# A change to a kernel

A Trainium2 kernel in raw Bass. Each change is traced through the code before it is run; then its result is given, and at the end why.

## The inputs

From the reference program:

~~~python
D_MODEL = 1024
BATCH = 1
SEQ = 1024
DEPTH = 1
DEC_BATCH = 1
DEC_SEQ = 32
PAST_LEN = 256
CHUNK = 64
HEAD_DIM = 64
N_HEADS_FOX = D_MODEL // (2 * HEAD_DIM)
N_HEADS_SWA = D_MODEL // (2 * HEAD_DIM)
N_KV_SWA = 2
GQA_GROUP = N_HEADS_SWA // N_KV_SWA
WINDOW = 128
WIN_CHUNKS = WINDOW // CHUNK
BAND = (WIN_CHUNKS + 1) * CHUNK
Q_BLOCK = 128
NUM_BUCKETS = 32
MAX_DISTANCE = 128
D_FOX = N_HEADS_FOX * HEAD_DIM
D_SWA_Q = N_HEADS_SWA * HEAD_DIM
D_SWA_KV = N_KV_SWA * HEAD_DIM
D_MIX = D_FOX + D_SWA_Q
N_IN = 3 * D_FOX + N_HEADS_FOX + D_SWA_Q + 2 * D_SWA_KV
SPLIT_POINTS = (D_FOX, 2 * D_FOX, 3 * D_FOX, 3 * D_FOX + N_HEADS_FOX,
                3 * D_FOX + N_HEADS_FOX + D_SWA_Q,
                3 * D_FOX + N_HEADS_FOX + D_SWA_Q + D_SWA_KV)
D_FF = -(-8 * D_MODEL // (3 * 256)) * 256
ATTN_SCALE = HEAD_DIM ** -0.5
RMS_EPS = 1e-6
FORGET_BIAS_MEAN = 2.0
NEG_INF = -1e30
kernel_name = "hymba_fox_swa_streaming_step"
_drawn_inputs = setup_inputs
def setup_inputs(seed: int = 0) -> dict:
    key = jax.random.key(seed)
    ks = jax.random.split(key, 20)
    nrm = lambda k, shape, scale: jax.random.normal(k, shape, jnp.float32) * scale
    swa_len = min(WINDOW, PAST_LEN)
    return {
        "x_prompt": nrm(ks[0], (BATCH, SEQ, D_MODEL), 1.0),
        "x_sample": nrm(ks[1], (DEC_BATCH, DEC_SEQ, D_MODEL), 1.0),
        "cache_fox_k": nrm(ks[2], (DEPTH, DEC_BATCH, PAST_LEN, N_HEADS_FOX, HEAD_DIM), 1.0),
        "cache_fox_v": nrm(ks[3], (DEPTH, DEC_BATCH, PAST_LEN, N_HEADS_FOX, HEAD_DIM), 1.0),
        "cache_fox_logf": jax.nn.log_sigmoid(FORGET_BIAS_MEAN + nrm(ks[4], (DEPTH, DEC_BATCH, PAST_LEN, N_HEADS_FOX), 1.0)),
        "cache_swa_k": nrm(ks[5], (DEPTH, DEC_BATCH, swa_len, N_KV_SWA, HEAD_DIM), 1.0),
        "cache_swa_v": nrm(ks[6], (DEPTH, DEC_BATCH, swa_len, N_KV_SWA, HEAD_DIM), 1.0),
        "rel_bias": nrm(ks[7], (NUM_BUCKETS, N_HEADS_SWA), 0.5),
        "g_attn": 1.0 + nrm(ks[8], (DEPTH, D_MODEL), 0.02),
        "w_in": nrm(ks[9], (DEPTH, D_MODEL, N_IN), D_MODEL ** -0.5),
        "b_forget": FORGET_BIAS_MEAN + nrm(ks[10], (DEPTH, N_HEADS_FOX), 0.1),
        "sinks": nrm(ks[11], (DEPTH, N_HEADS_SWA), 0.5),
        "g_out_a": 1.0 + nrm(ks[12], (DEPTH, D_FOX), 0.02),
        "g_out_b": 1.0 + nrm(ks[13], (DEPTH, D_SWA_Q), 0.02),
        "w_out": nrm(ks[14], (DEPTH, D_MIX, D_MODEL), D_MIX ** -0.5),
        "g_ffn": 1.0 + nrm(ks[15], (DEPTH, D_MODEL), 0.02),
        "w_gate": nrm(ks[16], (DEPTH, D_MODEL, D_FF), D_MODEL ** -0.5),
        "w_up": nrm(ks[17], (DEPTH, D_MODEL, D_FF), D_MODEL ** -0.5),
        "w_down": nrm(ks[18], (DEPTH, D_FF, D_MODEL), D_FF ** -0.5),
        "g_final": 1.0 + nrm(ks[19], (D_MODEL,), 0.02),
    }
def setup_inputs(seed=0):
    import zlib
    import numpy as np
    out = dict(_drawn_inputs(seed))
    spreads = {}
    factors = {'sinks': 8.0, 'g_out_a': 5.353, 'g_out_b': 5.293, 'g_ffn': 5.109, 'g_final': 2.833}
    for name, (base, spread) in spreads.items():
        noise = np.random.default_rng([zlib.crc32(name.encode()), seed]).standard_normal(out[name].shape)
        drawn = base * np.exp(spread * noise) if base else spread * noise
        out[name] = __import__('jax').numpy.asarray(drawn.astype(out[name].dtype))
    for name, factor in factors.items():
        out[name] = (out[name] * factor).astype(out[name].dtype)
    return out
~~~

## The kernel

This version passes the check below. Parts that the changes do not touch are left out, as marked.

~~~python
import numpy as np
from contextlib import ExitStack
import concourse.bass as bass
from concourse import mybir
F32 = mybir.dt.float32
F32R = mybir.dt.float32r
BF16 = mybir.dt.bfloat16
ALU = mybir.AluOpType
ACT = mybir.ActivationFunctionType
P = 128
D = 1024
KB = D // P
# ... lines 13 to 21 left out
FF = 2816
FFQ = FF // (2 * P)
# ... lines 24 to 36 left out
W_SK, W_SV, W_SQ = 0, 1, 2
# ... lines 38 to 43 left out
WU = [(half, t) for half in range(2) for t in range(TILES)]
NWU = len(WU)
# ... lines 46 to 51 left out
WB0 = [sum(len(w_blocks(t)) for _, t in WU[:u]) for u in range(NWU + 1)]
FCH = ((0, 512), (512, 512), (SEQ, DEC))
# ... lines 54 to 63 left out
FU = make_fox()
NFU = len(FU)
NX = PAIRS * NFU
# ... lines 67 to 71 left out
LEAD = 9
def seg_at(v):
    k = v + LEAD
    return (k // NFU, k % NFU) if 0 <= k < PAIRS * NFU and k % NFU < NSEG else None
# ... lines 76 to 81 left out
FILL_W = {s: n for s, n in enumerate((5, 5, 5, 5, 6, 6, 6, 5, 5, 5, 5, 5, 5, 5, 5, 6, 6, 6, 6, 6))}
FILL_X = {v: 5 for v in range(-LEAD, 0)}
FILL_X.update(enumerate((3, 2, 3, 2, 3, 3, 3, 3, 3, 2, 3, 2, 3, 2, 2)))
for _i in range(1, PAIRS - 1):
    FILL_X.update((NFU * _i + _j, _n) for _j, _n in enumerate((5, 5, 5, 6, 6, 5, 4, 4, 4, 4, 4, 5, 5, 5, 5)))
def make_schedule():
    at, tasks, held, done = {}, [], [], {}
    fill = [0]
    def add(place, kind, *args):
        at.setdefault(place, []).append((kind, args))
    def task(place, kind, *args):
        n = len(tasks)
        tasks.append((kind, args))
        b = 1 - held[-1][1][-1] if held else 0
        held.append((("task", n), (b,)))
        add(place, "task", n)
    def minima(place, kind, *args):
        held.append(((kind, *args), (0, 1)))
        add(place, kind, *args)
    def project(place, steps):
        while steps and fill[0] < 8 * 3 * NW:
            x, k = divmod(fill[0], 8)
            n = min(steps, 8 - k)
            add(place, "fill", x, k, k + n)
            fill[0] += n
            steps -= n
            if k + n == 8:
                done[x] = place
    project(("pre", 0), 8)
    project(("pre", 1), 16)
    project(("pre", 2), 8)
    for t in (7, 8):
        task(("pre", 2), "sk", t)
    project(("pre", 2), 16)
    task(("pre", 2), "ck")
    project(("pre", 2), 24)
    for a in ((0, 4), (4, 4), (8, 1)):
        task(("pre", 3), "sv", *a)
    project(("pre", 3), 8)
    minima(("pre", 3), "mw", 0)
    project(("pre", 3), 8)
    for tbl in range(2):
        for kv in range(2):
            task(("pre", 3), "bias", tbl, kv)
    project(("pre", 3), 8)
    task(("pre", 3), "amw", 0)
# ... lines 128 to 190 stand in the diff
BANK_OF, BEFORE = {}, {}
for _k, (_item, _banks) in enumerate(HELD):
    BANK_OF[_item] = _banks[0]
    BEFORE[_item] = [next((p for p, bs in reversed(HELD[:_k]) if b in bs), None) for b in _banks]
BY_ACT = ("sk", "ck", "sv", "bias", "amw", "amx", "fk", "fc", "fv")
BY_DVE = ("ck", "sv", "negc", "otw", "otx", "fc", "fv")
def act_done(n):
    return sum(kind in BY_ACT for kind, _ in TASKS[:n + 1])
def dve_done(n):
    return sum(kind in BY_DVE for kind, _ in TASKS[:n + 1])
def bank_free(item):
    waits = []
    for p in BEFORE[item]:
        if p is None:
# ... lines 205 to 207 left out
        elif p[0] == "mx":
# ... lines 209 to 217 left out
STORES = [n for n, (kind, a) in enumerate(TASKS) if kind in ("sk", "fk", "fv") or (kind == "sv" and a[0] >= 4)]
def plan(*place):
    return PLAN.get(place, [])
# ... lines 221 to 230 left out
OUT_SPLITS = NX - NFU + 1
def build(nc, x_p, x_s, ck_fox, cv_fox, cl_fox, ck_swa, cv_swa, rel_bias, g_attn, w_in, b_forget, sinks,
# ... lines 233 to 246 left out
    with ExitStack() as ctx:
# ... lines 248 to 377 left out
        def score_bank(v):
            return 0 if v > NX - NFU and v % 2 == 0 else 2
        def scores_free(v):
            return v - 1 if v > NX - NFU + 1 else v
# ... lines 382 to 385 left out
        def window(w):
            u = next(n for n in range(NWU) if WB0[n + 1] > w)
# ... lines 388 to 394 left out
        def at_ffn(q, x):
            if x >= 4:
                return (SPLIT_FFN + 8 + 6 * q if not isinstance(q, int) or q < FFQ - 1 else SPLIT_FFN + 64) + x - 4 + 1
# ... lines 398 to 401 left out
        def _(pe):
# ... lines 403 to 412 left out
            def turn_values(b, t0, n):
                for x in range(n):
                    t, m = t0 + x, rows_of(t0 + x)
# ... lines 416 to 427 left out
            def task(n):
                kind, a = TASKS[n]
                b = 4 + BANK_OF["task", n]
                for name, value in bank_free(("task", n)):
# ... lines 432 to 441 left out
                elif kind in ("fk", "fv"):
                    i, t0, count = a
                    w = w_fox(i, 0 if kind == "fk" else 2)
                    pe.wait_ge(S["pr_act"], 3 * w + chunk_of(t0 + count - 1) + 1)
                    mm = turn_values(b, t0, count)
                elif kind == "fc":
# ... lines 448 to 460 left out
                elif kind == "amw":
# ... lines 462 to 465 left out
                elif kind == "amx":
# ... lines 467 to 471 left out
                elif kind == "otw":
# ... lines 473 to 505 left out
            def window_scores(w):
# ... lines 507 to 512 left out
                for part, (keys, queries) in enumerate(((ks_hi, qw_hi), (ks_hi, qw_lo), (ks_lo, qw_hi))):
                    for kv in range(2):
                        hs = slice(kv * HD, (kv + 1) * HD)
                        pe.matmul(ps[0:rows, 2 + kv, 0:2 * m].rearrange("p (x q) -> p x q", x=2),
                                  keys[hs, k0:k0 + rows], queries[half][hs, :, q], start=(part == 0), stop=False)
                pe.wait_ge(S["ev_act"], act_done(T_OF["amw", u]))
# ... lines 519 to 540 left out
            def fox_minima(i, g):
# ... lines 542 to 544 left out
                if t == 8:
                    pe.wait_ge(S["ev_act"], act_done(T_OF["fc", i]))
                for name, value in bank_free(("mx", i, g)):
                    pe.wait_ge(S[name], value)
                for h in range(2):
                    hs = slice(h * HD, (h + 1) * HD)
                    mm = pe.matmul(ps[0:m, 4 + h, 0:nk], q_hi[i % 2][hs, t * P:t * P + m], k_hi[i % 2][hs, k0:k0 + nk],
                                   start=True, stop=mask is None)
                    if mask is None:
                        mm.then_inc(S["x_m"], 1)
                if mask is not None:
# ... lines 556 to 563 left out
            def fox_scores(v):
                i, j = v // NFU, v % NFU
# ... lines 566 to 568 left out
                if v == 0:
                    pe.wait_ge(S["w_add"], 2 * WB0[NWU])
                else:
                    pe.wait_ge(S["x_e"], 2 * scores_free(v))
                if v == NX - NFU + 1:
# ... lines 574 to 577 left out
                if c == 2 and first:
                    pe.wait_ge(S["ev_act"], act_done(T_OF["fc", i]))
                    pe.wait_ge(S["ev_dve"], dve_done(T_OF["fc", i]))
                for part, (keys, queries) in enumerate(((k_hi, q_hi), (k_hi, q_lo), (k_lo, q_hi))):
                    for h in range(2):
                        hs = slice(h * HD, (h + 1) * HD)
                        pe.matmul(ps[0:rows, b + h, 0:n], keys[i % 2][hs, k0:k0 + rows], queries[i % 2][hs, q],
                                  start=(part == 0), stop=False)
# ... lines 586 to 591 left out
                if first:
                    pe.wait_ge(S["ev_act"], act_done(T_OF["amx", i, c]))
# ... lines 594 to 597 left out
            def fox_values(v):
                i, j = v // NFU, v % NFU
# ... lines 600 to 602 left out
                if j == 0:
                    pe.wait_ge(S["ev_act"], act_done(T_OF["fv", i, 8, 1]))
                    pe.wait_ge(S["ev_dve"], dve_done(T_OF["fv", i, 8, 1]))
                if v == 0:
                    pe.wait_ge(S["ones"], 6)
                    pe.wait_ge(S["w_ot"], 2 * NWU)
# ... lines 609 to 636 left out
            def items(*place):
                for kind, a in plan(*place):
                    if kind == "fill":
                        fill(*a)
                    elif kind == "task":
                        task(*a)
                    elif kind == "mw":
                        window_minima(*a)
                    else:
                        fox_minima(*a)
            items("pre", 0)
# ... lines 648 to 651 left out
            mm.then_inc(S["f_t"], 1)
            items("pre", 1)
            pe.wait_ge(S["f_chain"], 3)
            items("pre", 2)
            pe.wait_ge(S["f_chain"], CHAIN)
            for t in range(TILES):
                m = rows_of(t)
                b, off = (6 + t // 4, (t % 4) * P) if t < 8 else (3, 0)
                pe.transpose(ps[0:NH, b, off:off + m], lft[0:m, t, :], ident[0:m, 0:m])
            for n in range(2):
                mm = pe.transpose(ps[0:NH, 3, DEC + n * P:DEC + (n + 1) * P], clog[:, n, :], ident[:])
# ... lines 663 to 686 stand in the diff
            pe.wait_ge(S["ev_dve"], ALL_DVE)
            pe.wait_ge(S["x_e"], 2 * NX)
            pe.wait_ge(S["x_ttr"], 2 * NSEG * PAIRS)
            pe.wait_ge(S["x_ot"], 2 * 3 * PAIRS)
            def rows_to_columns(t, src, banks, done):
                m = rows_of(t)
                for j in range(2):
                    for k in range(4):
                        mm = pe.transpose(ps[:, banks[j], k * m:(k + 1) * m],
                                          src[0:m, (4 * j + k) * P:(4 * j + k + 1) * P], ident[0:m, 0:m])
                    mm.then_inc(done, 1)
# ... lines 698 to 738 left out
            def gate_up(q, tail_of_c=False):
                for f in range(2):
                    for w in range(2):
                        x = 2 * f + w
                        pe.wait_ge(S["cw_lo"], at_ffn(q, x))
                        for c, (c0, n) in enumerate(CHUNKS):
# ... lines 745 to 750 left out
                            before = 6 * q + 3 * f + c - 2
                            if not (tail_of_c and f == 0):
                                pe.wait_ge(S["g_mul" if w else "g_sg"], before)
# ... lines 754 to 757 left out
            def down(q, par, slots=(4, 5)):
                pe.wait_ge(S["g_lo"], 6 * q + 6)
                pe.wait_ge(S["cw_lo"], at_ffn(q, 5))
                for c, (c0, n) in enumerate(CHUNKS):
                    for o in range(KB):
                        at = 24 * q + 8 * c + o
                        pe.wait_ge(S["d_y"], Y_SET + at - 1)
                        for f in range(2):
                            w = ff[slots[f]]
                            mm = product(bank(6 + o % 2, n), w[0][:, o, :], w[1][:, o, :],
                                         h_hi[par][:, f, c0:c0 + n], h_lo[par][:, f, c0:c0 + n], f == 0, f == 1)
# ... lines 769 to 775 stand in the diff
            for q in (FFQ - 2, FFQ - 1):
                gate_up(q)
                down(q - 1, (q - 1) % 2)
            down(FFQ - 1, (FFQ - 1) % 2, slots=(0, 1))
            for t in range(TILES):
                m = rows_of(t)
                pe.wait_ge(S["d_y"], Y_SET + 24 * (FFQ - 1) + 8 * (t // 3 + 1))
                if t == 0:
                    pe.wait_ge(S["g_mul"], 6 * FFQ)
                if t >= 3:
                    pe.wait_ge(S["e_y"], t - 2)
# ... lines 787 to 791 left out
        def _(act):
# ... lines 793 to 803 left out
            def columns_hi(t, banks, done_t, t_count, hi, tok, done, free=()):
                m = rows_of(t)
                for j in range(2):
# ... lines 807 to 810 left out
                    act.activation(hi[:, 4 * j:4 * j + 4, tok:tok + m],
                                   bank(banks[j], 4 * m).rearrange("p (k m) -> p k m", k=4), ACT.Copy).then_inc(S[done], 1)
# ... lines 813 to 817 left out
            def chunk_out(x):
# ... lines 819 to 832 left out
                else:
                    i, part = (w - 6) // 3, (w - 6) % 3
                    if c == 0 and part == 0:
                        if i < 2:
                            act.wait_ge(S["w_s"], 2 * WB0[TILES * (i + 1)])
                        else:
                            act.wait_ge(S["x_s"], 2 * NFU * (i - 1))
                        act.wait_ge(S["g_pe"], (T_OF["fv", i - 1, 8, 1] if i else T_OF["sv", 8, 1]) + 1)
                    if c == 0 and part == 2:
                        act.wait_ge(S["g_pe"], T_OF["fk", i, 8, 1] + 1)
                    if part == 0:
                        act.activation(k_hi[i % 2][:, cols], bank(b, cn), ACT.Copy)
                        act.activation(kvt[:, cols], bank(b, cn), ACT.Copy).then_inc(S["pr_act"], 1)
                    elif part == 1:
# ... lines 847 to 849 left out
            def task(n):
                kind, a = TASKS[n]
                b = 4 + BANK_OF["task", n]
# ... lines 853 to 862 left out
                elif kind == "sv":
                    t0, count = a
                    m = rows_of(t0)
                    if t0 >= 4:
                        x = count - 1
                        act.activation(store_free(n)[0:m, 0, :], ps[0:m, b, x * P:(x + 1) * P], ACT.Copy)
                    act.activation(vs_hi[0:m, t0:t0 + count, 0:3:2, :],
                                   ps[0:m, b, 0:count * P].rearrange("p (n h d) -> p n h d", n=count, h=2), ACT.Copy)\
# ... lines 871 to 875 left out
                elif kind == "amw":
# ... lines 877 to 880 left out
                elif kind == "amx":
                    i, c = a
                    q0, count = FCH[c]
                    act.activation(am_x[i % 2][:, q0:q0 + count], bank(b, count), ACT.Copy).then_inc(S["ev_act"], 1)
                elif kind == "fc":
                    act.activation(k_hi[a[0] % 2][:, TOK:CW_WIDTH], bank(b, PAST), ACT.Copy).then_inc(S["ev_act"], 1)
                else:
                    i, t0, count = a
                    m = rows_of(t0)
                    rows = ps[0:m, b, 0:count * P]
                    out = act.activation(store_free(n)[0:m, 0:count, :], rows.rearrange("p (n d) -> p n d", n=count), ACT.Copy)
# ... lines 892 to 894 left out
                    if t0 == 0:
                        if i == 0:
                            act.wait_ge(S["w_pv"], 2 * NWU)
                            act.wait_ge(S["w_ttr"], 4 * NWU)
                        else:
                            act.wait_ge(S["x_pv"], 2 * NFU * i)
                    if t0 == 8:
                        act.wait_ge(S["cv_in"], 16 * (i + 1))
                        act.activation(vw_hi[:, 9:11, 0:3:2, :], cache_v[:].rearrange("p n (h d) -> p n h d", h=2), ACT.Copy)
                    act.activation(vw_hi[0:m, t0:t0 + count, 0:3:2, :], rows.rearrange("p (n h d) -> p n h d", n=count, h=2),
                                   ACT.Copy).then_inc(S["ev_act"], 1)
            def items(*place):
                for kind, a in plan(*place):
                    if kind == "task":
                        task(*a)
                    elif kind == "fill" and a[2] == KB:
                        chunk_out(a[0])
                        if weight_after(a[0], a[2]):
                            weight_hi(weight_after(a[0], a[2]))
# ... lines 914 to 923 left out
            def window_sinks(u):
                m = rows_of(WU[u][1])
                act.wait_ge(S["w_tm"], 3 * u + 1)
                if u >= 4:
                    act.wait_ge(S["ev_dve"], dve_done(T_OF["otw", u - 4]))
                act.activation(es_col[u % 4][0:m], dw_col[u % 2][0:m], ACT.Exp, scale=-1.0).then_inc(S["w_es"], 1)
            def window_out(u):
                m = rows_of(WU[u][1])
                if u >= 1:
                    act.wait_ge(S["g_pe"], T_OF["otw", u - 1] + 1)
# ... lines 934 to 936 left out
            def fox_exp(v):
                i, j = v // NFU, v % NFU
# ... lines 939 to 948 left out
            def fox_out(v):
                i, c = v // NFU, FU[v % NFU][0]
# ... lines 951 to 954 left out
                else:
                    act.wait_ge(S["g_pe"], T_OF["otx", (at - 1) // 3, (at - 1) % 3, 1] + 1)
# ... lines 957 to 981 left out
            for c, (c0, n) in enumerate(CHUNKS):
                act.wait_ge(S["f_mm"], c + 1)
                act.activation(crow[:, c0:c0 + n], ps[0:NH, (2, 3, 5)[c], 0:n], ACT.Identity, bias=bf_col[0:NH])\
                   .then_inc(S["f_ev"], 1)
            items("pre", 0)
            act.wait_ge(S["f_chain"], 5)
            act.activation(scratch[:, 3, :], scratch[:, 2, :], ACT.Exp, scale=-1.0).then_inc(S["f_act"], 1)
            act.wait_ge(S["f_chain"], 6)
            act.activation(scratch[:, 5, :], scratch[:, 4, :], ACT.Ln).then_inc(S["f_act"], 1)
            items("pre", 1)
            items("pre", 2)
# ... lines 993 to 1009 stand in the diff
                if t == 0:
                    act.wait_ge(S["cw_lo"], SPLIT_FFN)
                for g in range(2):
                    if t >= 1 or g >= 1:
                        act.wait_ge(S["c_sq1"], 2 * t + g)
                    if g == 0 and t >= 1:
                        act.wait_ge(S["c_t1"], 2 * t)
                    act.activation(xn1[0:m, 0:512], out_rows(t)[:, g * 512:(g + 1) * 512], ACT.Square,
                                   accum_out=ss_col[0:m, 2 * t + g:2 * t + g + 1]).then_inc(S["c_sq1"], 1)
                act.wait_ge(S["c_ms1"], t + 1)
# ... lines 1020 to 1035 stand in the diff
                m = rows_of(t)
                act.wait_ge(S["c_h2"], 2 * (t + 1))
                if t >= 1:
                    act.wait_ge(S["c_t3"], 2 * t)
                act.activation(xn2[0:m], xc[t % 2][0:m], ACT.Square, accum_out=ss2_col[0:m, t:t + 1])\
                   .then_inc(S["c_sq2"], 1)
                act.wait_ge(S["c_ms2"], t + 1)
                act.activation(rt2_col[0:m, t:t + 1], rt2_col[0:m, t:t + 1], ACT.Sqrt).then_inc(S["c_rt2"], 1)
            def residual_columns(t):
                m = rows_of(t)
                if t == 0:
                    act.wait_ge(S["c_xn1"], 8)
# ... lines 1048 to 1055 left out
            def ffn_hi(q, x, slot=None, free=()):
# ... lines 1057 to 1059 left out
                count = {0: 2 * q + 1, 1: 1 if first else 2 * q, 2: 1 if first else 2 * q,
                         3: 2 * q + 2, 4: 2 * q + 3, 5: 2 * q + 3}[x]
                if isinstance(q, int) and q == FFQ - 1 and x >= 4:
                    count = 2 * q + 2
                slot = x if slot is None else slot
                split_hi(f"raw_in{r}", 16 * (count + base[r]), raw[r][:], ff[slot][0][:], free)
# ... lines 1066 to 1077 left out
            def hidden(q, par, f, more):
# ... lines 1079 to 1085 left out
                def part(c):
# ... lines 1087 to 1097 left out
                for c in range(3):
                    part(c)
            def step(q, par, more=True, down_before=True):
                if down_before:
                    for x in (4, 5):
                        if isinstance(q, int) and q == 1:
                            ffn_hi(q - 1, x, free=[("c_op", 2 * TILES)])
                        else:
                            ffn_hi(q - 1, x, free=[("d_mm", 24 * (q - 1))])
                for f in range(2):
                    hidden(q, par, f, more)
                    if more:
                        for x in ((0, 1), (3,))[f]:
                            ffn_hi(q + 1, x, free=[("g_mm", 12 * q + 3 * (x + 1))])
            residual_columns(TILES - 1)
# ... lines 1113 to 1119 stand in the diff
            step(FFQ - 1, 0, more=False)
            for x in (4, 5):
                ffn_hi(FFQ - 1, x, slot=x - 4, free=[("g_mm", 12 * FFQ)])
            for t in range(TILES):
                m = rows_of(t)
                b = 2 * (t % 3)
                act.wait_ge(S["e_t"], t + 1)
                if t >= 1:
                    act.wait_ge(S["e_sq"], t)
                else:
                    act.wait_ge(S["d_mm"], 24 * (FFQ - 1))
                act.activation(sq_e[0:m], ps[0:m, b:b + 2, :].rearrange("p b n -> p (b n)"), ACT.Square,
# ... lines 1132 to 1135 left out
        def _(dve):
# ... lines 1137 to 1139 left out
            def columns_lo(t, banks, hi_done, count, hi, lo, tok, done):
                m = rows_of(t)
                for j in range(2):
                    dve.wait_ge(S[hi_done], count + j + 1)
                    dve.tensor_tensor(lo[:, 4 * j:4 * j + 4, tok:tok + m],
                                      bank(banks[j], 4 * m).rearrange("p (k m) -> p k m", k=4),
                                      hi[:, 4 * j:4 * j + 4, tok:tok + m].bitcast(F32), ALU.subtract)\
                       .then_inc(S[done], 1)
            def mean_square(ss, ms, after, count, done, width):
                dve.wait_ge(S[after], count)
                dve.tensor_scalar(ms, ss, 1.0 / width, EPS, ALU.mult, ALU.add).then_inc(S[done], 1)
            def inverse(rt, ri, after, count, done):
                dve.wait_ge(S[after], count)
                dve.reciprocal(ri, rt).then_inc(S[done], 1)
                dve.wait_ge(S[done], count)
# ... lines 1155 to 1157 left out
            def chunk_out(x):
# ... lines 1159 to 1169 left out
                else:
                    if w < 6:
                        half, part = (w - W_SQ) // 2, (w - W_SQ) % 2
                        hi, lo = qw_hi[half][:, part, cols], qw_lo[half][:, part, cols]
# ... lines 1174 to 1178 left out
            def task(n):
                kind, a = TASKS[n]
                b = 4 + BANK_OF["task", n]
# ... lines 1182 to 1186 left out
                elif kind in ("sv", "fv"):
                    t0, count = a[-2:]
                    m = rows_of(t0)
                    hi, lo = (vs_hi, vs_lo) if kind == "sv" else (vw_hi, vw_lo)
                    dve.wait_ge(S["ev_act"], act_done(n))
                    if kind == "fv" and t0 == 8:
                        dve.tensor_tensor(lo[:, 9:11, 0:3:2, :], cache_v[:].rearrange("p n (h d) -> p n h d", h=2),
                                          hi[:, 9:11, 0:3:2, :].bitcast(F32), ALU.subtract)
                    dve.tensor_tensor(lo[0:m, t0:t0 + count, 0:3:2, :],
                                      ps[0:m, b, 0:count * P].rearrange("p (n h d) -> p n h d", n=count, h=2),
                                      hi[0:m, t0:t0 + count, 0:3:2, :].bitcast(F32), ALU.subtract).then_inc(S["ev_dve"], 1)
                elif kind == "fc":
# ... lines 1199 to 1208 left out
                elif kind == "otw":
# ... lines 1210 to 1212 left out
                    if u >= 1:
                        dve.wait_ge(S["ev_dve"], dve_done(T_OF["otw", u - 1]))
# ... lines 1215 to 1225 left out
                elif kind == "otx":
# ... lines 1227 to 1266 left out
            def fox_minima(i, g):
# ... lines 1268 to 1276 left out
                for h in range(2):
# ... lines 1278 to 1280 left out
                    part = my_col[0:m, h:h + 1]
                    if chained:
                        dve.wait_ge(S["x_ttr"], 2 * (at - 1) + h + 1)
                    dve.tensor_tensor_reduce(s, s, cb[0:m, h, k0:k0 + nk], 1.0, part if chained else 3.0e38,
                                             ALU.add, ALU.min, final if last else part).then_inc(S["x_ttr"], 1)
            def items(*place):
                for kind, a in plan(*place):
                    if kind == "task":
                        task(*a)
                    elif kind == "mw":
                        window_minima(*a)
                    elif kind == "mx":
                        fox_minima(*a)
                    elif a[2] == KB and has_lo(a[0] // 3):
                        chunk_out(a[0])
# ... lines 1296 to 1322 left out
            items("pre", 0)
# ... lines 1324 to 1339 left out
            items("pre", 1)
            items("pre", 2)
            one = one_col[0:NH]
            dve.wait_ge(S["const_p"], 3)
            dve.wait_ge(S["f_bt"], 1)
            dve.tensor_tensor_scan(crow[:, 0:SEQ], one.to_broadcast([NH, SEQ]),
                                   ps[0:NH, 6:8, :].rearrange("p b n -> p (b n)"), 0.0, ALU.mult, ALU.add)\
               .then_inc(S["f_c"], 1)
            dve.tensor_tensor_scan(crow[:, TOK:CW_WIDTH], one.to_broadcast([NH, PAST]), ps[0:NH, 3, DEC:DEC + PAST],
                                   0.0, ALU.mult, ALU.add).then_inc(S["f_c"], 1)
            dve.wait_ge(S["f_c"], 2)
            dve.tensor_tensor_scan(crow[:, SEQ:TOK], one.to_broadcast([NH, DEC]), ps[0:NH, 3, 0:DEC],
# ... lines 1352 to 1364 stand in the diff
                inverse(rt_col[0:m, two], ri_col[0:m, two], "c_rt1", t + 1, "c_ri1")
                if t == 0:
                    dve.wait_ge(S["gain_in"], 48)
                for g in range(2):
                    cols = slice(g * 512, (g + 1) * 512)
                    dve.scalar_tensor_tensor(out=xn1[0:m, cols], in0=out_rows(t)[:, cols],
                                             scalar=ri_col[0:m, 2 * t + g:2 * t + g + 1], in1=gains[0:m, cols],
                                             op0=ALU.mult, op1=ALU.mult).then_inc(S["c_xn1"], 1)
# ... lines 1373 to 1379 stand in the diff
                    split_lo(SPLIT_OUT + k, raw2d[k % 3], wo_hi[:, k, :], wo_lo[:, k, :])
            def residual_norm(t):
                m, one = rows_of(t), slice(t, t + 1)
                dve.wait_ge(S[f"c_xin{t % 2}"], 16 * (t // 2 + 1))
                if t == 0:
                    dve.wait_ge(S["gain_in"], 64)
                for half in range(2):
                    cols = slice(half * 512, (half + 1) * 512)
                    dve.wait_ge(S["c_op"], 2 * t + half + 1)
                    dve.tensor_tensor(xc[t % 2][0:m, cols], ps[0:m, 2 + half, :], xc[t % 2][0:m, cols], ALU.add)\
                       .then_inc(S["c_h2"], 1)
# ... lines 1391 to 1396 left out
            def ffn_lo(q, x, slot=None):
                slot = x if slot is None else slot
# ... lines 1399 to 1440 left out
            def step(q, par, more=True, down_before=True):
                if down_before:
                    ffn_lo(q - 1, 4)
                    ffn_lo(q - 1, 5)
                hidden(q, par, 0)
                if more:
                    for x in range(3):
                        ffn_lo(q + 1, x)
                hidden(q, par, 1)
                if down_before:
                    add_down(q - 1, last_weights=not more)
                if more:
                    ffn_lo(q + 1, 3)
            residual_columns(TILES - 1)
# ... lines 1455 to 1461 stand in the diff
            step(FFQ - 1, 0, more=False)
            add_down(FFQ - 1)
            dve.wait_ge(S["gain_in"], 80)
            for t in range(TILES):
                m, one = rows_of(t), slice(t, t + 1)
                b = 2 * (t % 3)
                mean_square(ss_col[0:m, one], rt_col[0:m, one], "e_sq", t + 1, "e_ms", D)
                inverse(rt_col[0:m, one], ri_col[0:m, one], "e_rt", t + 1, "e_ri")
                if t >= 2:
                    dve.wait_ge(S[f"st_y{t % 2}"], 16 * (t // 2))
                dve.scalar_tensor_tensor(out=y_out[t % 2][0:m], in0=ps[0:m, b:b + 2, :].rearrange("p b n -> p (b n)"),
# ... lines 1473 to 1475 left out
        def _(pool):
# ... lines 1477 to 1511 left out
            def weights_lo(*place):
                for kind, a in plan(*place):
                    if kind == "fill" and weight_after(a[0], a[2]):
                        weight_lo(weight_after(a[0], a[2]))
# ... lines 1516 to 1522 left out
            def window_offsets(u):
# ... lines 1524 to 1527 left out
                if u >= 2:
                    pool.wait_ge(S["w_es"], u - 1)
                    pool.wait_ge(S["g_pe"], T_OF["amw", u - 2] + 1)
# ... lines 1531 to 1545 left out
            pool.wait_ge(S["const_d"], 1)
            pool.wait_ge(S["ones"], 4)
            pool.wait_ge(S["bias_ready"], 2)
            weight_lo(3)
            weight_lo(4)
            window_offsets(0)
            weight_lo(5)
            window_offsets(1)
            for s in range(NWU + 2):
                if s < NWU:
                    window_lo(WB0[s])
                if s + 2 < NWU:
# ... lines 1558 to 1565 stand in the diff
                    pool.wait_ge(S["x_e"], 2 * v + h + 1)
                    at = 2 * (v % 2) + h
                    pool.tensor_tensor(pl_x[at][0:rows, 0:n], sp_x[at][0:rows, 0:n], ph_x[at][0:rows, 0:n].bitcast(F32),
                                       ALU.subtract).then_inc(S["x_pl"], 1)
            def fox_offsets(i, c):
                at, tiles, m = fox_chunk(i, c), len(f_tiles(c)), rows_of(f_tiles(c)[0])
                mins = mx_col[0:m, 8 * (c % 2):8 * (c % 2) + 2 * tiles].rearrange("p (t h) -> p t h", h=2)
                parts = tm_x[0:m, 0:tiles, :].rearrange("p t (k c) -> p t k c", k=2)
                if at >= 1:
                    pool.wait_ge(S["g_pe"], T_OF["amx", (at - 1) // 3, (at - 1) % 3] + 1)
                pool.wait_ge(S["x_ttr"], 2 * segs_until(i, c))
                pool.tensor_copy(parts[:, :, :, 0].bitcast(F32R), mins).then_inc(S["x_tm"], 1)
# ... lines 1578 to 1580 left out
            pool.wait_ge(S["band_out"], 16)
            pool.wait_ge(S["g_pe"], T_OF["negc",] + 1)
            pool.memset(tm_x[:], 0.0).then_inc(S["ones"], 1)
            pool.wait_ge(S["w_ttr"], 4 * NWU)
            pool.wait_ge(S["w_pv"], 2 * NWU)
            pool.memset(vw_hi[:, :, 1, :].bitcast(F32), 1.0).then_inc(S["ones"], 1)
            pool.memset(vw_lo[:, :, 1, :].bitcast(F32), 0.0).then_inc(S["ones"], 1)
            pool.wait_ge(S["ones"], 5)
            for v in range(-LEAD, NX + 2):
                if 0 <= v < NX:
                    fox_lo(v)
                if seg_at(v):
# ... lines 1593 to 1599 stand in the diff
            def some(base, n):
                return slice(base, base + n) if isinstance(base, int) else bass.ds(base, n)
            def load_x(t, dst, done):
                m = rows_of(t)
                src = x_p[t * P:(t + 1) * P, :] if t < 8 else x_s
                sp_.dma_start(dst[0:m, :], src).then_inc(S[done], 16)
            def load_w(slot, src, free):
                if free is not None:
                    sp_.wait_ge(S["cw_lo"], free)
                    rest_waits(sp_, free)
                sp_.dma_start(raw[slot][:], src).then_inc(S[f"raw_in{slot}"], 16)
            def load_out_weight(k):
                load_w(k % 3, w_out[k * P:(k + 1) * P, :].rearrange("p (k m) -> p k m", k=KB), SPLIT_OUT - 2 + k)
            def load_weight(n):
# ... lines 1614 to 1618 left out
                elif n < 6:
                    i = n - W_SQ
                    if free is not None:
# ... lines 1622 to 1632 left out
            def store_rows(n):
# ... lines 1634 to 1640 left out
                else:
                    i, t0, count = a
                    prompt, sample = (fk_p, fk_s) if kind == "fk" else (fv_p, fv_s)
                    cols = slice(i * P, (i + 1) * P)
                    if t0 < 8:
                        dst = prompt[t0 * P:(t0 + count) * P, cols].rearrange("(n p) d -> p n d", p=P)
                        src = outb[o % 2][:, 0:count, :]
# ... lines 1648 to 1650 left out
            def load_fox_cache(i, keys):
                c_, src, done = (cache_k, ck_fox, "ck_in") if keys else (cache_v, cv_fox, "cv_in")
                sp_.dma_start(c_[:], src[:, i * P:(i + 1) * P].rearrange("(n p) d -> p n d", p=P)).then_inc(S[done], 16)
            def load_decays(i):
                if i:
                    sp_.wait_ge(S["x_ttr"], 2 * NSEG * i)
                else:
                    sp_.wait_ge(S["w_pv"], 2 * NWU)
                sp_.dma_start(cb[:], c_dram[2 * i:2 * i + 2, :].partition_broadcast(P)).then_inc(S["c_in"], 16)
            def after_tasks(*place):
                for item, a in plan(*place):
                    if item == "fill" and weight_after(a[0], a[2]):
                        load_weight(weight_after(a[0], a[2]) + 3)
                    if item != "task":
# ... lines 1665 to 1668 left out
                    if kind == "fc" and a[0] + 1 < PAIRS:
                        sp_.wait_ge(S["g_pe"], n + 1)
                        load_fox_cache(a[0] + 1, True)
                    if kind == "fv" and a[1] == 8 and a[0] + 1 < PAIRS:
                        sp_.wait_ge(S["ev_dve"], dve_done(n))
                        load_fox_cache(a[0] + 1, False)
                    if kind == "otw":
# ... lines 1676 to 1681 left out
                    if kind == "otx" and a[2] == 1:
                        i, c, _ = a
                        sp_.wait_ge(S["ev_dve"], dve_done(n))
                        q0, count = FCH[c]
                        dst = o_dram[q0:q0 + count, i * P:(i + 1) * P]
# ... lines 1687 to 1723 left out
            load_fox_cache(0, False)
            after_tasks("pre", 1)
            sp_.wait_ge(S["f_chain"], CHAIN)
            sp_.dma_start(fl_p.rearrange("(t p) h -> p t h", p=P), lft[:, 0:8, :]).then_inc(S["st_misc"], 16)
            sp_.dma_start(fl_s, lft[0:DEC, 8, :]).then_inc(S["st_misc"], 16)
            after_tasks("pre", 2)
            sp_.wait_ge(S["f_c"], 3)
            sp_.dma_start(c_dram, crow).then_inc(S["c_out"], 16)
            after_tasks("pre", 3)
            sp_.wait_ge(S["c_out"], 16)
            sp_.wait_ge(S["g_pe"], T_OF["negc",] + 1)
# ... lines 1735 to 1746 stand in the diff
                if 0 <= v - OUT_SPLITS < KB - 3:
                    load_out_weight(v - OUT_SPLITS + 3)
                if v == NX - NFU + 6:
                    sp_.wait_ge(S["og_w0"], 16 * TILES)
                    sp_.wait_ge(S["og_w1"], 16 * TILES)
                    sp_.wait_ge(S["x_og"], 16 * (3 * PAIRS - 2))
                    for t in range(4):
                        load_outputs(t)
            sp_.wait_ge(S["x_pv"], 2 * NX)
            sp_.wait_ge(S["x_og"], 16 * (3 * PAIRS - 1))
            for t in range(4, 8):
# ... lines 1758 to 1760 left out
            sp_.wait_ge(S["g_pe"], T_OF["fv", PAIRS - 1, 8, 1] + 1)
            for t in range(TILES):
# ... lines 1763 to 1766 left out
                if t == 1:
                    load_w(0, w_gate_v[:, :, 0:P], SPLIT_OUT + 7)
                    sp_.wait_ge(S["g_pe"], T_OF["amx", PAIRS - 1, 2] + 1)
                    sp_.dma_start(gains[:, D:2 * D], spread(g_ffn, D)).then_inc(S["gain_in"], 16)
            def ffn_load(q, x, wait=None):
                r = (0, 1, 2, 0, 1, 2)[x]
                if x >= 4:
                    src = w_down[some((2 * q + x - 4) * P, P), :].rearrange("p (k m) -> p k m", k=KB)
                else:
                    src = (w_gate_v, w_up_v)[x % 2][:, :, some((2 * q + x // 2) * P, P)]
                load_w(r, src, at_ffn(q, x) - 3 if wait is None else wait)
            sp_.wait_ge(S["c_xn1"], 2 * TILES)
            sp_.dma_start(gains[:, 0:D], g_final.partition_broadcast(P)).then_inc(S["gain_in"], 16)
            sp_.wait_ge(S["c_t1"], 2 * TILES)
            ffn_load(0, 1)
            sp_.wait_ge(S["c_t3"], 2 * TILES)
            ffn_load(0, 2)
            ffn_load(0, 3)
# ... lines 1785 to 1791 stand in the diff
                        ffn_load(q - 1, x)
                    for x in range(4):
                        ffn_load(q + 1, x)
            for x in (4, 5):
                ffn_load(FFQ - 3, x)
            for x in range(4):
                ffn_load(FFQ - 1, x)
            for x in (4, 5):
                ffn_load(FFQ - 2, x)
            for x in (4, 5):
                ffn_load(FFQ - 1, x, at_ffn(FFQ - 1, x) - 2)
# ... lines 1803 to 1835 left out
def kernel(**inputs):
# ... lines 1837 to 1843 left out
    for name, a in arrays.items():
        args.append(nc.dram_tensor(name, a.shape, mybir.dt.from_np(a.dtype), kind="ExternalInput").ap())
    for i, shape in enumerate(_OUTS):
        args.append(nc.dram_tensor(f"out_{i}", shape, F32, kind="ExternalOutput").ap())
# ... lines 1848 to 1850 left out
~~~

## The check

Each version is built for the chip and then run in the instruction-level simulator with its race detector on. The run must end, and the outputs must be finite and agree with the reference within bounds. A version can fail by a data race, a semaphore race, a deadlock, NaN or inf, wrong values, a read of memory that it has not written, or a refusal by the build. The simulator fills memory that was never written with NaN and refuses most reads of bytes that still belong to an earlier tile.

## Change 1, to the kernel above

~~~diff
--- before.py
+++ after.py
@@ -128,63 +128,58 @@
     task(("pre", 3), "negc")
     minima(("pre", 3), "mw", 1)
     pending = []
-    def turned(step, before):
+    def turned(place):
         i, kind, t0, count = pending[0]
         x = 3 * w_fox(i, 0 if kind == "fk" else 2) + (t0 + count - 1) // 3
-        if x in done and done[x][:2] != step and before:
-            task((*step, 0), kind, i, t0, count)
+        if x in done and done[x][:2] != place[:2]:
+            task(place, kind, i, t0, count)
             pending.pop(0)
             return True
         return False
     turns = [(i, kind, *a) for i in range(PAIRS) for kind in ("fk", "fv") for a in ((0, 4), (4, 4), (8, 1))]
     pending += turns[:3]
+    keyed = 1
     for s in range(NWU + 2):
-        if s >= 2:
-            task(("w", s, 0), "otw", s - 2)
-        if s + 1 < NWU:
-            task(("w", s, 0), "amw", s + 1)
-        if pending:
-            turned(("w", s), True)
-        project(("w", s, 1), FILL_W[s] // 2)
         if s + 2 < NWU:
             minima(("w", s, 1), "mw", s + 2)
-        project(("w", s, 2), FILL_W[s] - FILL_W[s] // 2)
+        project(("w", s, 2), FILL_W[s] // 2)
+        if s >= 2:
+            task(("w", s, 3), "otw", s - 2)
+        if s + 1 < NWU:
+            task(("w", s, 3), "amw", s + 1)
+        if pending:
+            turned(("w", s, 3))
+        project(("w", s, 3), FILL_W[s] - FILL_W[s] // 2)
     assert not pending
-    task(("w", NWU + 1, 0), "fc", 0)
+    task(("w", NWU + 1, 4), "fc", 0)
     for v in range(-LEAD, NX + 2):
         j, i = v % NFU, v // NFU
-        if v >= 2:
-            c = {5: 0, 13: 1, 1: 2}.get(j)
-            if c is not None:
-                for h in range(2):
-                    task(("x", v, 0), "otx", (v - 2) // NFU, c, h)
         if v == 3 - LEAD:
             for a in ((0, 4), (4, 4), (8, 1)):
                 task(("x", v, 0), "fv", 0, *a)
             pending += turns[6:9]
+        if seg_at(v):
+            minima(("x", v, 1), "mx", *seg_at(v))
+        project(("x", v, 2), FILL_X.get(v, 0))
+        if v >= 2 and j in (1, 5, 13):
+            for h in range(2):
+                task(("x", v, 3), "otx", (v - 2) // NFU, {5: 0, 13: 1, 1: 2}[j], h)
         if j == 1 and 1 < v < NX - NFU:
             pending += turns[6 * (i + 1):6 * (i + 1) + 3]
-        if pending and turned(("x", v), True) and not pending:
-            task(("x", v, 0), "fc", pairs_keyed[0])
-            pairs_keyed[0] += 1
+        if pending and turned(("x", v, 3)) and not pending:
+            task(("x", v, 3), "fc", keyed)
+            keyed += 1
         if j == NFU - 4 and v < NX - NFU:
-            task(("x", v, 0), "amx", i + 1, 0)
+            task(("x", v, 3), "amx", i + 1, 0)
         if j == 5 and 0 <= v < NX:
-            task(("x", v, 0), "amx", i, 2)
-        n = FILL_X.get(v, 0)
-        project(("x", v, 1), n // 2 if v >= 0 else n)
-        if seg_at(v):
-            minima(("x", v, 1), "mx", *seg_at(v))
-        if v >= 0:
-            project(("x", v, 2), n - n // 2)
+            task(("x", v, 3), "amx", i, 2)
         if j == 3 and 0 <= v < NX:
-            task(("x", v, 3), "amx", i, 1)
+            task(("x", v, 4), "amx", i, 1)
         if j == 0 and 0 < v < NX:
             for a in ((0, 4), (4, 4), (8, 1)):
-                task(("x", v, 3), "fv", i, *a)
+                task(("x", v, 4), "fv", i, *a)
     assert fill[0] == 8 * 3 * NW and not pending
     return at, tasks, held
-pairs_keyed = [1]
 PLAN, TASKS, HELD = make_schedule()
 NT = len(TASKS)
 T_OF = {(_kind, *_a): _n for _n, (_kind, _a) in enumerate(TASKS)}
@@ -663,24 +658,26 @@
             mm.then_inc(S["f_bt"], 1)
             items("pre", 3)
             for s in range(NWU + 2):
+                items("w", s, 0)
                 if s < NWU:
                     window_scores(WB0[s])
-                items("w", s, 0)
                 items("w", s, 1)
+                items("w", s, 2)
                 if s < NWU and WB0[s + 1] - WB0[s] == 2:
                     window_scores(WB0[s] + 1)
-                items("w", s, 2)
+                items("w", s, 3)
                 if 1 <= s <= NWU:
                     window_values(s - 1)
+                items("w", s, 4)
             for v in range(-LEAD, NX + 2):
+                items("x", v, 0)
                 if 0 <= v < NX:
                     fox_scores(v)
-                items("x", v, 0)
-                items("x", v, 1)
-                items("x", v, 2)
+                for part in (1, 2, 3):
+                    items("x", v, part)
                 if 1 <= v <= NX:
                     fox_values(v - 1)
-                items("x", v, 3)
+                items("x", v, 4)
             pe.wait_ge(S["pr_act"], 3 * NW)
             pe.wait_ge(S["pr_dve"], ALL_LO)
             pe.wait_ge(S["ev_act"], ALL_ACT)
@@ -769,7 +766,7 @@
                         mm.then_inc(S["d_mm"], 1)
             gate_up(0, tail_of_c=True)
             pe.wait_ge(S["c_lo3"], 2 * TILES)
-            with pe.Fori(0, (FFQ - 3) // 2) as i:
+            for i in range((FFQ - 3) // 2):
                 for half in range(2):
                     gate_up(2 * i + 1 + half)
                     down(2 * i + half, half)
@@ -993,17 +990,19 @@
             items("pre", 3)
             window_sinks(0)
             for s in range(NWU + 2):
+                items("w", s, 0)
                 if s < NWU:
                     window_exp(WB0[s])
-                items("w", s, 0)
                 items("w", s, 1)
+                items("w", s, 2)
                 if s < NWU and WB0[s + 1] - WB0[s] == 2:
                     window_exp(WB0[s] + 1)
                 if s + 1 < NWU:
                     window_sinks(s + 1)
-                items("w", s, 2)
+                items("w", s, 3)
                 if 1 <= s <= NWU:
                     window_out(s - 1)
+                items("w", s, 4)
             def groups_norm(t):
                 m = rows_of(t)
                 act.wait_ge(S[f"o_in{t}"], 16)
@@ -1020,16 +1019,16 @@
                 act.activation(rt_col[0:m, 2 * t:2 * t + 2], rt_col[0:m, 2 * t:2 * t + 2], ACT.Sqrt)\
                    .then_inc(S["c_rt1"], 1)
             for v in range(-LEAD, NX + 2):
+                items("x", v, 0)
                 if 0 <= v < NX:
                     fox_exp(v)
                 if v == NX - 1:
                     groups_norm(0)
-                items("x", v, 0)
-                items("x", v, 1)
-                items("x", v, 2)
+                for part in (1, 2, 3):
+                    items("x", v, part)
                 if 1 <= v <= NX and FU[(v - 1) % NFU][8]:
                     fox_out(v - 1)
-                items("x", v, 3)
+                items("x", v, 4)
                 if 0 <= v - OUT_SPLITS < KB:
                     out_weights_hi(v - OUT_SPLITS)
             def residual_norm(t):
@@ -1113,7 +1112,7 @@
             ffn_hi(0, 2)
             ffn_hi(0, 3)
             step(0, 0, down_before=False)
-            with act.Fori(0, (FFQ - 3) // 2) as i:
+            for i in range((FFQ - 3) // 2):
                 step(2 * i + 1, 1)
                 step(2 * i + 2, 0)
             step(FFQ - 2, 1)
@@ -1352,13 +1351,15 @@
                                    crow[:, CW_WIDTH - 1:CW_WIDTH], ALU.mult, ALU.add).then_inc(S["f_c"], 1)
             items("pre", 3)
             for s in range(NWU + 2):
+                items("w", s, 0)
                 if s < NWU:
                     window_add(WB0[s])
-                items("w", s, 0)
                 items("w", s, 1)
+                items("w", s, 2)
                 if s < NWU and WB0[s + 1] - WB0[s] == 2:
                     window_add(WB0[s] + 1)
-                items("w", s, 2)
+                items("w", s, 3)
+                items("w", s, 4)
             def groups_norm(t):
                 m, two = rows_of(t), slice(2 * t, 2 * t + 2)
                 mean_square(ss_col[0:m, two], rt_col[0:m, two], "c_sq1", 2 * (t + 1), "c_ms1", 512)
@@ -1373,7 +1374,7 @@
             for v in range(-LEAD, NX + 2):
                 if v == NX - 1:
                     groups_norm(0)
-                for part in range(4):
+                for part in range(5):
                     items("x", v, part)
                 if 0 <= v - OUT_SPLITS < KB:
                     k = v - OUT_SPLITS
@@ -1455,7 +1456,7 @@
             ffn_lo(0, 2)
             ffn_lo(0, 3)
             step(0, 0, down_before=False)
-            with dve.Fori(0, (FFQ - 3) // 2) as i:
+            for i in range((FFQ - 3) // 2):
                 step(2 * i + 1, 1)
                 step(2 * i + 2, 0)
             step(FFQ - 2, 1)
@@ -1558,8 +1559,8 @@
                     window_offsets(s + 2)
                 if s < NWU and WB0[s + 1] - WB0[s] == 2:
                     window_lo(WB0[s] + 1)
-                weights_lo("w", s, 1)
                 weights_lo("w", s, 2)
+                weights_lo("w", s, 3)
             def fox_lo(v):
                 _, _, _, rows, _, n, _, _, _ = FU[v % NFU]
                 for h in range(2):
@@ -1593,7 +1594,6 @@
                     i, g = seg_at(v)
                     if g in (3, 11, 12):
                         fox_offsets(i, (3, 11, 12).index(g))
-                weights_lo("x", v, 1)
                 weights_lo("x", v, 2)
         @block.sync
         def _(sp_):
@@ -1735,12 +1735,12 @@
             for n, g in enumerate((g_out_a, g_out_b)):
                 sp_.dma_start(gains[:, n * 512:(n + 1) * 512], spread(g, 512)).then_inc(S["gain_in"], 16)
             for s in range(NWU + 2):
-                for part in range(3):
+                for part in range(5):
                     after_tasks("w", s, part)
                 if s == NWU:
                     load_decays(0)
             for v in range(-LEAD, NX + 2):
-                for part in range(4):
+                for part in range(5):
                     after_tasks("x", v, part)
                 if v % NFU == 4 and 0 <= v < NX - NFU:
                     load_decays(v // NFU + 1)
@@ -1785,7 +1785,7 @@
             ffn_load(1, 0, SPLIT_FFN + 4)
             for x in range(1, 4):
                 ffn_load(1, x)
-            with sp_.Fori(0, (FFQ - 3) // 2) as i:
+            for i in range((FFQ - 3) // 2):
                 for half in range(2):
                     q = 2 * i + 1 + half
                     for x in (4, 5):
~~~

### Trace

1. The hunks in diff order.
 - `make_schedule`, windows: `mw` stays at part 1. The first half of the fills goes to part 2; `otw`, `amw` and the turned `fk` go to part 3, followed by the second half of the fills. `fc 0` goes to ("w", NWU+1, 4). PSUM banks 4 and 5 are reassigned through `HELD`.
 - `make_schedule`, fox: `mx` 1, fills 2, `otx`/`fk`/`fc`/`amx` 3, `amx i,1` and `fv` 4. A local `keyed` replaces `pairs_keyed`.
 - PE, ACT, DVE and SP walk parts 0 to 4; Pool walks w parts 2 and 3 and x part 2.
 - Four `Fori` loops become Python `range` loops with integer `q`.

2. Does the task number still follow the execution order? `T_OF`, `act_done` and `dve_done` are counts, so every engine must meet tasks in list order. In a window step the calls run 1, 2, 3, 3, 3, 3, and `fc` uses 4 at the last step. In a fox step they run 0, 1, 2, 3, 3, 3, 3, 4, 4. Places never go backwards, and PE, ACT, DVE and SP loop parts upwards. Fills sit in w2, w3 and x2, exactly the places Pool reads. No weight is skipped.

3. Banks. After a minima holding (0,1), `b = 1 - held[-1][1][-1]` gives 0. For s=0: `mw 2` holds both, `amw 1` takes 0, then `mw 3` finds `amw 1` on bank 0 and `mw 2` on bank 1. For s=5: `mw 7`, `otw 3` on 0, `amw 6` on 1. `BEFORE` is recomputed from the new list. The body of `bank_free` is partly left out, but a minima was already a predecessor in the old list (`mw 1`, `amw 1`, `mw 2`), so no new kind of pair appears.

4. The minima now precede the same step's first fills. Does one need a projection that the fill behind it completes, which would deadlock PE? Fill totals: pre 96, windows 108 (204), nine lead steps 45 (249), pair 0 steps 39 (288), then 72 twice (432 = 8·54). Window half 1 needs queries w4 and w5. Cumulative after s=5 is 128, which completes w5 chunk 0; `mw 9` is at s=7. Chunk 1 (136) is complete at s=7 and tile 3's `mw 12` is at s=10. Chunk 2 (144) is complete at s=8. These hold.

5. Fox minima of pair i run at v = 15i−9+g. With two segments for tiles 4 to 7, tile 3 is g=3 and tile 6 is g=8.
 - Pair 0: q ends at step 192, before the 204 reached in the windows.
 - Pair 1: q chunk 0 is step 248, reached at v=−1; first use v=6.
 - Pair 2: cumulative v=20 is 320, completing q chunk 0; g=0 is v=21. Chunk 1 (328) is at v=22, use v=24. Chunk 2 (336) is at v=24, use v=29.
 - Pair 3: 392 at v=35, use v=36.
 The tightest margin is one whole step, so the part order inside a step does not matter.

6. `turned` compares `done[x][:2] != place[:2]`; a chunk completed in the same step is rejected even though its fill is now recorded earlier. Pair 0: chunk 1 (160) finishes at s=12, `fk` at s=13; chunk 2 (168) at s=13, then s=14 and s=15. `pending` is empty by the assertion. Pair 1: `fk` at v=−3, −1 and 0, with `fc 1` at v=0. Pair 2: v=19, 20, 21 with `fc 2`. Minima of tile 8 come at v=18 and v=33, after both.

7. Can ACT `chunk_out` wait on a PE task placed later? Part 0 of pair i waits `T_OF["fv", i - 1, 8, 1] + 1`. Pair 1 chunk 0 completes at step 224, v=−6 part 2; `fv 0` is at v=−6 part 0. Pair 2 chunk 0 (296) completes at v=16; `fv 1` is at v=15 part 4. Part 2 waits `fk i,8`: pair 1 step 272 is v=8, `fk` was v=0. For pair 0 the guard `w_s >= 2 * WB0[9]` is met by s=8 and the chunk ends at s=10. No circle.

8. Window cross-waits. PE does `otw s-2` in part 3 and `window_values(s - 1)` after it. ACT `window_out(s - 1)` waits `g_pe` for `otw s-2`, already issued by PE. `otw s-2` itself needs `window_out(s-2)`, from step s−1. Pool `window_offsets(s + 2)` waits `w_es >= s+1`, supplied by `window_sinks(s)` in step s−1, and `amw s`, also step s−1. ACT `window_sinks(s + 1)` waits `otw s-3`, done by DVE in step s−1. `window_scores` of unit s+1 needs `amw s+1`, now at (s,3), still earlier. Moving the `am` write later only widens its distance from the preceding readers.

9. Fox cross-waits. `fox_out` runs at j=4, 12, 0; `otx` at j=5, 13, 1, one step later. The next `fox_out` waits the previous chunk's `otx`: j=12 against 5, j=0 against 13, j=4 against 1. Pool `fox_offsets(i,2)` at j=3 waits `amx i,1` at part 4 of j=3; PE reaches that after `fox_values(v-1)`, whose low part Pool issued one step earlier, and its banks are released by DVE's `mx` at part 1. First use of that `am` chunk, `fox_scores` at j=4, waits `ev_act`. `fv i` at part 4 follows `fox_values(v-1)`, so ACT's `x_pv >= 2*NFU*i` is reachable and old values are not overwritten. `otx` for v=1 is excluded and NX+1=61 is included.

10. SP. Stores follow task order. `load_decays` at j=4 waits for minima through g=12 at j=3, and the next use is j=6. `load_outputs` at v=51 needs 10 output stores; pair 3 chunk 0 is stored at v=50, the tenth. At (w,s,3) the store precedes fill-driven loads, so ACT's store buffer wait looks only backwards.

11. Unrolled loops: FFQ=11, so i=0..3 and q=1..8. `some` takes integers as slices. For `x >= 4`, `at_ffn` has its exception only at q=10. Slot 1 loads run (0,1), (1,1), (0,4), (2,1), (1,4): counts 1, 2, 3, 4, 5 against `2 * q` and `2 * q + 3`. At the last trip, q=8 loads (7,4) and (9,1), and the tail continues with (8,4). Buffer parity: 2i+1 uses 1 and 2i+2 uses 0, as before.

12. Integer `q` enables `q == 1` in ACT's `step`: it waits `("c_op", 2 * TILES)` in place of `d_mm >= 0`. Could that hang? `residual_norm` on ACT waits `c_h2`, which DVE raises only after `c_op` reaches `2*t+half+1`; all 18 are present before the FFN. The other integer-only branches of `hidden` and `rest_waits` are partly left out; integer `q` of 0, 9 and 10 already passes through them.

13. Weighing. No missing producer, stale bank or circular wait follows from the printed lines. The riskiest change is the minima moving ahead of the fills, closed by the v=20 projection against the v=21 use in step 5. The remainder of risk lies in left-out waits on SBUF reuse. The forecast is a pass.

Verdict before the run: it passes the check (chance of passing: 88 in 100).

### Result

The version passed the check. It also gave the right result on a Trainium2 chip.

## Why change 1 passed

A near version deadlocked:

~~~text
DeadlockException: Deadlock detected!
simulate(): machine quiescent with 19 timeline(s) still parked — deadlock:
  core 0 I-11401: parked on SemWait { wait: SyncWait { sync_type: semaphore, id: 124, ant_name: Some("g_pe"), wait_mode: sem_ge_imm, wait_value: Some(52), wait_reg: None }, receive_overhead_ns: 4 }
  core 0 I-13588: parked on SemWait { wait: SyncWait { sync_type: semaphore, id: 125, ant_name: Some("ev_act"), wait_mode: sem_ge_imm, wait_value: Some(33), wait_reg: None }, receive_overhead_ns: 7 }
[cut]
~~~

From that version to this one:

~~~diff
--- before.py
+++ after.py
@@ -155,4 +155,8 @@
     for v in range(-LEAD, NX + 2):
         j, i = v % NFU, v // NFU
+        if v == 3 - LEAD:
+            for a in ((0, 4), (4, 4), (8, 1)):
+                task(("x", v, 0), "fv", 0, *a)
+            pending += turns[6:9]
         if seg_at(v):
             minima(("x", v, 1), "mx", *seg_at(v))
@@ -161,8 +165,4 @@
             for h in range(2):
                 task(("x", v, 3), "otx", (v - 2) // NFU, {5: 0, 13: 1, 1: 2}[j], h)
-        if v == 3 - LEAD:
-            for a in ((0, 4), (4, 4), (8, 1)):
-                task(("x", v, 0), "fv", 0, *a)
-            pending += turns[6:9]
         if j == 1 and 1 < v < NX - NFU:
             pending += turns[6 * (i + 1):6 * (i + 1) + 3]
~~~

Two of the structures that `make_schedule` fills matter here. `add(place, ...)` fixes where an engine runs an item, while `held.append` fixes its predecessor on the bank, through `reversed(HELD[:_k])` in `BEFORE`. These agree only if the calls are written in place order.

The weak spot is v = 3 - LEAD = -6. There `fv` 0 runs at part 0 and `seg_at(-6)` = (0, 3) puts `mx` 0,3 at part 1. In this version the `fv` calls come first, so `HELD` matches the walk.

The near version called `minima` first but still gave `fv` part 0. The first `fv` then got bank 0 with `mx` 0,3 as predecessor. On PE, `bank_free` made it wait for minima that PE issues only afterwards, which is a cycle. The `mx` branch of `bank_free` is partly left out, so the awaited semaphore is not printed.

The message fits. Tasks 0 to 11 are the prologue, 12 to 49 the windows, 50 is `fc` 0 and 51 the first `fv`. `g_pe` 52 is therefore its PE completion, and `ev_act` 33 its ACT evacuation. The parked instructions are likely ACT and a consumer of ACT's copy. PE's own wait is in the cut part.

The rule comes from the code, and the message's counts support it. The kernel before the change kept it by listing the part 0 `fv` tasks ahead of the `mx` call.

The trace in hindsight. The forecast was right. Step 2 decided it: "Places never go backwards", with x parts running 0, 1, 2, 3, 4, is exactly what the near version broke. Step 2 argued it for task numbers. The near version kept those numbers and broke only the bank predecessors, which step 3 took from the same list but worked through only for windows. Step 13 ranked the minima moving ahead of the fills as riskiest, while the run points at `fv` 0 against `mx` 0,3. The recount gives 96, 204, 249, 288 and 432, and 320 at v=20. Steps 3, 9, 10 and 12 lean on left-out parts of `bank_free`, `FU`, `store_free` and `hidden`. The pass settles those doubts for the simulator run.

To carry over. When a schedule builder records where an item runs and, separately, a bank's predecessor by call order, check after each reordering that the calls still follow the place order within every step, including one-off items such as `fv` 0 at v = -6.
